# A change to a kernel

A Trainium2 kernel in raw Bass. Each change is traced through the code before it is run; then its result is given, and at the end why.

## The inputs

From the reference program:

~~~python
D_MODEL = 1024
BATCH = 1
SEQ = 1024
DEPTH = 2
DEC_BATCH = 8
DEC_SEQ = 8
PAST_LEN = 2048
PAGE_SIZE = 128
N_EVEN = (DEPTH + 1) // 2
N_ODD = DEPTH // 2
HALF_W = D_MODEL // 2
H_A = 4
DV_A = HALF_W // H_A
DK_A = DV_A // 2
RET_CHUNK = 128
RET_THETA = 10000.0
G_B = 4
DG_B = HALF_W // G_B
MLP_CHUNK = 128
H_C = 4
DK_C = 128
DV_C = HALF_W // H_C
HGRN_CHUNK = 64
HD_D = 64
HQ_D = HALF_W // HD_D
HKV_D = 2
WINDOW = 128
ROPE_THETA = 500000.0
ROT_DIM_D = HD_D // 4
N_MEM = 256
H_X = 4
HD_X = 128
D_FF = ((8 * D_MODEL // 3 + 255) // 256) * 256
CONV_W = 3
EPS = 1e-6
EVEN_SIZES = (H_A * DK_A, H_A * DK_A, H_A * DV_A, H_A * DV_A, G_B * DG_B, G_B * DG_B)
ODD_SIZES = (H_C * DK_C, H_C * DK_C, H_C * DV_C, H_C * DV_C, HQ_D * HD_D, HKV_D * HD_D, HKV_D * HD_D)
EVEN_OUT = H_A * DV_A + G_B * DG_B
ODD_OUT = H_C * DV_C + HQ_D * HD_D
kernel_name = 'hybrid_retention_gmlp_hgrn2_swa_step'
F32 = jnp.float32
~~~

The reference program's inputs, by name, type and shape:

~~~text
x_prompt: float32 [1, 1024, 1024]
x_sample: float32 [8, 8, 1024]
state_ret: float32 [1, 8, 4, 64, 128]
state_hgrn: float32 [1, 8, 4, 128, 128]
cache_swa_k: float32 [1, 8, 128, 2, 64]
cache_swa_v: float32 [1, 8, 128, 2, 64]
cache_mem_k: float32 [2, 8, 256, 4, 128]
cache_mem_v: float32 [2, 8, 256, 4, 128]
state_ffn_conv: float32 [2, 8, 2, 2816]
mem_prompt: float32 [1, 256, 1024]
norm_mix_g: float32 [2, 1024]
norm_mem_g: float32 [2, 1024]
norm_ffn_g: float32 [2, 1024]
ev_w_in: float32 [1, 1024, 2560]
ev_w_out: float32 [1, 1024, 1024]
ret_gn_g: float32 [1, 4, 128]
mlp_norm_g: float32 [1, 4, 128]
mlp_w_s: float32 [1, 4, 128, 128]
mlp_b_s: float32 [1, 4, 128]
od_w_in: float32 [1, 1024, 2816]
od_w_out: float32 [1, 1024, 1024]
hgrn_lb_logits: float32 [2, 512]
hgrn_onorm_g: float32 [1, 4, 128]
swa_qnorm_g: float32 [1, 64]
swa_knorm_g: float32 [1, 64]
swa_sinks: float32 [1, 8]
mem_w_q: float32 [2, 1024, 512]
mem_w_kv: float32 [2, 1024, 1024]
mem_qnorm_g: float32 [2, 128]
mem_knorm_g: float32 [2, 128]
mem_w_o: float32 [2, 512, 1024]
ffn_w_gate: float32 [2, 1024, 2816]
ffn_w_up: float32 [2, 1024, 2816]
ffn_conv_w: float32 [2, 3, 2816]
ffn_conv_b: float32 [2, 2816]
ffn_w_down: float32 [2, 2816, 1024]
~~~

## The kernel

This version passes the check below. Parts that the changes do not touch are left out, as marked.

~~~python
from contextlib import ExitStack
import numpy as np
import concourse.bass as bass
from concourse import mybir
F32 = mybir.dt.float32
F32R = mybir.dt.float32r
ALU = mybir.AluOpType
ACT = mybir.ActivationFunctionType
AX = mybir.AxisListType
P = 128
D = 1024
KT = D // P
SEQ, NB, NS = 1024, 8, 8
S = NB * NS
T = SEQ + S
NBLK = SEQ // P
HEADS = 4
DK_A = 64
FF = 2816
FT = FF // P
MEM = 256
WIN = 128
EPS = 1e-6
# ... lines 24 to 29 left out
    def __init__(self, sem):
        self.sem, self.base = sem, 0
    def at(self, n):
        return n + self.base
# ... lines 34 to 36 left out
    def __init__(self, sem):
        self.sem, self.n, self.term = sem, 0, None
    def now(self):
        return self.n if self.term is None else self.term + self.n
    def next(self):
        self.n += 1
        return self.now()
# ... lines 44 to 49 left out
    def __init__(self, buf=None, first=0, func=None, times=None, rows=None, residual=False, norm=None, rotate=None, into=None,
                 squares=False, heads=None, tiles=None):
        self.heads, self.tiles = heads, tiles
        self.buf, self.first, self.func, self.times, self.rows, self.residual = buf, first, func, times, rows, residual
        self.norm, self.rotate, self.into, self.squares = norm, rotate, into, squares
class Meanwhile:
    def __init__(self, vector, scalar):
        self.vector, self.scalar = vector, scalar
class Early:
    def __init__(self, loads, vector, scalar):
        self.loads, self.vector, self.scalar = loads, vector, scalar
class Lead:
    def __init__(self, srcs, gain=None, inv=None, spill=False, reload=None, arriving=None, summed=False):
        self.summed = summed
        self.srcs, self.gain, self.inv, self.spill, self.reload, self.arriving = srcs, gain, inv, spill, reload, arriving
# ... lines 65 to 69 left out
def _build(nc, io, ctx):
# ... lines 71 to 75 left out
    def count(name):
        if name not in counts:
            counts[name] = Count(sem(name))
        return counts[name]
    base = (nc.sbuf_base + 31) // 32 * 32
    slab = [0]
    def place(name, floats, dtype=F32, at=None):
# ... lines 83 to 88 left out
    X, _ = place("residual", KT * T)
    Hf, at = place("work_h", 2 * KT * T)
    HHf, _ = place("moving_hi", KT * T, F32R, at)
    HLf, _ = place("moving_lo", KT * T, F32R, at + KT * T)
    Rf, at = place("work_r", 13 * T)
    HIDH, _ = place("hidden_hi", PART * T, F32R, at)
    HIDL, _ = place("hidden_lo", PART * T, F32R, at + PART * T)
    MEMHI, _ = place("memory_hi", KT * MEM, F32R, at + 8 * T)
    MEMLO, _ = place("memory_lo", KT * MEM, F32R, at + 2048)
    Wf, at = place("work_w", 6 * D)
# ... lines 99 to 101 left out
    CST, _ = place("constants", 4 * T + 1408)
    COS, SIN, SPARE, MASK = CST[:, 0:T], CST[:, T:2 * T], tiled(CST[:, 2 * T:4 * T]), CST[:, 4 * T:4 * T + 1408]
    IDENT, ROT, ONES, ONES128, ONES64 = (place(n, P)[0] for n in ("ident", "rot", "ones1024", "ones128", "ones64"))
    GAIN, _ = place("gains", 3 * KT)
    COL, _ = place("columns", 64)
    SM, _ = place("small", 80)
    EPSC, _ = place("eps", 1)
    ONE, _ = place("one", 1)
    CENTER, _ = place("center", P)
    ctx.enter_context(nc.sbuf_tensor("slab", [P, slab[0]], F32))
    X, H, R = tiled(X), tiled(Hf), tiled(Rf)
    HH, HL, HIDH, HIDL = tiled(HHf), tiled(HLf), tiled(HIDH), tiled(HIDL)
    OT = X
    PS = ctx.enter_context(nc.psum_tensor("psum", [P, 8, 512], F32))
    OTf = X[:, :, :].rearrange("p a b -> p (a b)")
    PSf = PS[:, :, :].rearrange("p a b -> p (a b)")
    def view(flat, at, *dims):
        n = 1
        for d in dims:
            n *= d
        v = flat[:, at:at + n]
        if len(dims) == 2:
            v = v.rearrange("p (a b) -> p a b", b=dims[1])
        if len(dims) == 3:
            v = v.rearrange("p (a b c) -> p a b c", b=dims[1], c=dims[2])
        return v
    dve_own, pool_own = Chain(sem("dve_own")), Chain(sem("pool_own"))
    w_loaded = [count(f"w_loaded{s}") for s in range(2)]
    w_split = count("w_split")
# ... lines 131 to 133 left out
    loaded, stored, reloaded = count("loaded"), count("stored"), count("reloaded")
    stores = [0]
    def store(eng, dst, src):
        eng.dma_start(dst, src).then_inc(stored.sem, 16)
        stores[0] += 16
# ... lines 139 to 142 left out
            def _(pool):
                for z in zero:
                    nc.gpsimd.memset(z, 0.0).then_inc(cleared.sem, 1)
            @block.sync
            def _(sp):
                if zero:
                    sp.wait_ge(cleared.sem, cleared.at(len(zero)))
                for dst, src in pairs:
                    sp.dma_start(dst, src).then_inc(loaded.sem, 16)
                sp.wait_ge(loaded.sem, loaded.at(16 * len(pairs)))
# ... lines 153 to 175 left out
    def load_weights(sp, pick, chunks, then, o=0, all_split=False):
# ... lines 177 to 180 left out
        rounds(sp, chunks, body, start=1 if prefetched[0] else 0)
# ... lines 182 to 225 left out
    squared, square_used, summed, rooted = count("squared"), count("square_used"), count("summed"), count("rooted")
    hi_made, lo_made = count("hi_made"), count("lo_made")
    arrived = [count(f"x_arrived{q}") for q in range(KT // 2)]
    SQ, ACC = [R[:, 9, :], R[:, 10, :]], R[:, 11, :]
# ... lines 230 to 246 left out
    def sum_squares(pe, bank):
        for out, (b, w) in ((PS[:, 6, :], (0, 512)), (PS[:, 7, :], (512, 512)), (PS[:, bank, 448:512], (1024, 64))):
            last = pe.matmul(out, ONES[:, :], ACC[:, b:b + w], start=True, stop=True)
        last.then_inc(summed.sem, 1)
    def onto_residual(dve, c, s, o, squares):
        dve.wait_ge(tile_full.sem, tile_full.at(c + (o + 1)))
        for ps, a, m, rows in pieces(3 * s):
# ... lines 254 to 295 left out
    def moved_in(block, pick, kt, chunks, then, lead, split_on="gpsimd", loads=(), after_split=None, first=()):
# ... lines 297 to 316 left out
        def _(pool):
            if split_on == "gpsimd":
                split_weights(nc.gpsimd, kt, chunks, skip)
            split_ahead(pool, chunks, then)
            if after_split:
                after_split(pool)
        return skip
    def products(pe, src, kt, chunks, spans, paced=None, norm=False, turn=None, o=0, summed_before=False):
# ... lines 325 to 360 left out
    def project(pick, src, kt, chunks, to, spans=SPANS, then=None, lead=None, split_on="gpsimd",
                loads=(), meanwhile=None, zero=(), early=None):
# ... lines 363 to 414 left out
                def _(dve):
                    split_weights(nc.vector, kt, chunks, skip)
# ... lines 417 to 547 left out
            def _(pe):
                for b, (srcs, dsts) in enumerate(pairs):
                    for x, v in enumerate(srcs):
                        m = v.shape[1]
                        last = pe.transpose(PS[0:m, b, x * P:(x + 1) * P], v, IDENT[:, :])
                    last.then_inc(turned.sem, 1)
            @block.scalar
            def _(act):
                for b, (srcs, dsts) in enumerate(pairs):
                    act.wait_ge(turned.sem, turned.at(b + 1))
                    m = srcs[0].shape[1]
                    ps = PS[0:m, b, 0:len(srcs) * P].rearrange("p (j n) -> p j n", n=P)
                    for dst, c in dsts:
                        act.activation(dst, ps[:, :, c], ACT.Copy)
        turned.adds(len(pairs))
    def pieces(bank, spans=SPANS):
# ... lines 564 to 566 left out
    def cut(buf, tile, a, m, rows):
        v = buf[:, bass.ds(tile, 1), a:a + m].rearrange("p a b -> p (a b)")
        return v.rearrange("p (r b) -> p r b", r=rows) if rows > 1 else v
# ... lines 570 to 574 left out
        squared, summed, rooted = count("tile_squared"), count("tile_summed"), count("tile_rooted")
        meaned, centered, scaled, turned = count("tile_meaned"), count("tile_centered"), count("tile_scaled"), count("tile_center_made")
# ... lines 577 to 639 left out
                def _(pool):
                    for t in range(n_t):
                        pool.wait_ge(scaled.sem, scaled.at(t + 1))
                        nc.gpsimd.tensor_tensor(dsts[t], srcs[t], times[t], ALU.mult)
                        if beside:
                            beside[2](pool, t)
            if loads:
                @block.sync
                def _(sp):
                    for dst, src in loads:
                        sp.dma_start(dst, src).then_inc(loaded.sem, 16)
                    sp.wait_ge(loaded.sem, loaded.at(16 * len(loads)))
                    if beside:
                        beside[3](sp)
# ... lines 654 to 664 left out
            def _(pe):
                for t, x in enumerate(tiles):
                    if t >= 2:
                        pe.wait_ge(taken.sem, taken.at(t - 1))
                    for n, (a, m) in enumerate(SPANS):
                        last = pe.matmul(PS[:, 3 * (t % 2) + n, 0:m], ROT[:, :], x[:, a:a + m], start=True, stop=True)
                    last.then_inc(rotated.sem, 1)
            @block.gpsimd
            def _(pool):
                for t, x in enumerate(tiles):
                    pool.wait_ge(rotated.sem, rotated.at(t + 1))
                    nc.gpsimd.tensor_tensor(x, x, COS[:, :], ALU.mult).then_inc(cosined.sem, 1)
# ... lines 677 to 693 left out
        def _(sp):
            for dst, src in consts:
                sp.dma_start(dst, src).then_inc(loaded.sem, 16)
            for c in range(2):
                sp.dma_start(slot(WRAW[c], KT), chunk(io["ev_w_in"][:, 512:1024], KT, c)).then_inc(w_loaded[c].sem, 16)
            prefetched[0] = 2
            sp.wait_ge(loaded.sem, loaded.at(16 * len(consts)))
# ... lines 701 to 719 left out
    env.hi_made, env.summed, env.rooted = hi_made, summed, rooted
    env.sum_squares, env.roots, env.pass_of, env.w_split = sum_squares, roots, pass_of, w_split
    env.ONES = ONES
    env.COL = COL
    env.COS = COS
    env.CST = CST
    env.EPSC = EPSC
# ... lines 727 to 734 left out
    env.Hf = Hf
    env.IDENT = IDENT
    env.MASK = MASK
    env.ONES128 = ONES128
# ... lines 739 to 742 left out
    env.PS = PS
    env.PSf = PSf
    env.R = R
    env.ROT = ROT
    env.Rf = Rf
# ... lines 748 to 756 left out
    env.count = count
    env.cut = cut
    env.dve_own = dve_own
# ... lines 760 to 766 left out
    env.store = store
    env.stored = stored
    env.stores = stores
    env.tile_norm = tile_norm
    env.view = view
# ... lines 772 to 775 left out
    env.lo_made = lo_made
# ... lines 777 to 782 left out
    env.ACC = ACC
# ... lines 784 to 794 left out
    def run(stage, *args, **options):
        stage(*args, **options)
# ... lines 797 to 802 left out
def _layer0(nc, io, env, run):
    g = env
    X, H, OT, R, Rf, Hf, OTf, PS, PSf, view, count, P_ = g.X, g.H, g.OT, g.R, g.Rf, g.Hf, g.OTf, g.PS, g.PSf, g.view, g.count, P
    MASK, COS, SIN, COL, SM, IDENT = g.MASK, g.COS, g.SIN, g.COL, g.SM, g.IDENT
    dve_own = g.dve_own
# ... lines 808 to 818 left out
    INV = g.SPARE[:, 1, :]
    ws = [g.columns(w_in[:, 512 * i:512 * (i + 1)], KT, 4) for i in range(5)]
    out = g.columns(io["ev_w_out"], KT, 8)
    run(g.project, ws[1][0], HHL, KT, 4, To(OT, times=INV, rows=VA), then=ws[4], lead=Lead([X[:, k, :] for k in range(KT)], gain=0, inv=INV, arriving=True), loads=tables)
    run(g.project, ws[4][0], HHL, KT, 4, To(OT, func=ACT.Gelu, times=INV, rows=VB), then=ws[0])
    centered, squared, var, rooted, rows = (count(n) for n in ("gate_centered", "gate_squared", "gate_var", "gate_rooted", "gate_rows"))
# ... lines 825 to 851 left out
        act.activation(inv, inv, ACT.Sqrt, scale=1.0 / P, bias=g.EPSC[:, 0:1]).then_inc(rooted.sem, 1)
    run(g.project, ws[0][0], HHL, KT, 4, To(R, 0, times=INV, rotate=(g.ROT, COS, SIN, OT[:, 0, :])), then=ws[2])
    run(g.project, ws[2][0], HHL, KT, 4, To(OT, 0, func=ACT.Silu, times=INV), then=ws[3], meanwhile=Meanwhile([center_rows, scale_rows, gain_rows], root_rows))
    for c in (centered, squared, var, rooted, rows):
        c.adds(1)
    run(g.project, ws[3][0], HHL, KT, 4, To(OT, 4, func=ACT.Gelu, times=INV), then=out)
# ... lines 858 to 864 left out
    def retention():
# ... lines 866 to 870 left out
        with nc.Block() as block:
            @block.tensor
            def _(pe):
# ... lines 874 to 885 left out
                for j, (a, m) in enumerate(TOK):
                    AT, KD, QD = bufs(j)
# ... lines 888 to 911 left out
            def _(dve):
                dve.memset(STATE[0], 0.0).then_inc(s_ready.sem, 1)
                def operands(j):
                    a, m = TOK[j]
                    b = 6 * (j % 2)
                    AT, KD, QD = bufs(j)
# ... lines 918 to 944 left out
            def _(act):
                for j, (a, m) in enumerate(TOK):
                    act.wait_ge(o_ready.sem, o_ready.at(j + 1))
                    act.activation(H[:, 0:4, a:a + m], PS[:, 3, :].rearrange("p (h n) -> p h n", n=P)[:, :, 0:m], ACT.Copy).then_inc(o_out.sem, 1)
# ... lines 949 to 951 left out
    def new_sample_states():
        spread, made, updated = count("spread"), count("states_made"), count("states_updated")
        VBD = view(Rf, 0, 2, NB, 256)
        KD = view(COS[:, :], 512, 2, P)
# ... lines 956 to 968 left out
            def _(pe):
                for pr in range(2):
                    pe.wait_ge(spread.sem, spread.at(pr + 1))
                    for c in range(4):
                        pe.matmul(PS[:, pr * 4 + c, :], KD[0:S, pr, :], VBD[0:S, pr, 2 * c:2 * c + 2, :].rearrange("p a b -> p (a b)"), start=True, stop=True).then_inc(made.sem, 1)
# ... lines 974 to 1003 left out
    def mix_bias(dve, t):
# ... lines 1005 to 1008 left out
        for j in steps[t]:
            a, m = TOK[j]
            dve.wait_ge(mixed.sem, mixed.at(j + 1))
            ps, tmp = PS[:, 6 + j % 2, :].rearrange("p (g t) -> p g t", t=P), mix_room(j)
# ... lines 1013 to 1026 left out
    def keep_chunk(sp):
        g.store(sp, io["chunk_v_sample"], VB[0:S, 8, :])
        sp.wait_ge(g.stored.sem, g.stored.at(g.stores[0]))
# ... lines 1030 to 1033 left out
        beside=(mix_product, mix_bias, mix_gate, keep_chunk))
    mixed.adds(9)
    mix_taken.adds(9)
# ... lines 1037 to 1043 stand in the diff
    last_turned = count("att_last_turned")
    n = len(units)
    outs, k = [], 0
    for u in units:
        k += u.last
        outs.append(k)
    def probs(u):
        return view(room, (u % 2) * 1024, 4, 256) if units[u].G > 1 else view(room, (u % 2) * 1024, 1, 256)
    def turned_probs(u):
        return view(room, 2048 + (u % 2) * 1024, 2, 4, P)
    def stat(u, k):
        return SM[:, (u % 2) * 32 + 4 * k:(u % 2) * 32 + 4 * k + 4]
# ... lines 1056 to 1058 left out
    with nc.Block() as block:
        @block.tensor
        def _(pe):
            def scores(u):
# ... lines 1063 to 1074 left out
            def outputs(u):
# ... lines 1076 to 1094 left out
        def _(dve):
            def peak(u):
# ... lines 1097 to 1100 left out
                if x.mask is not None:
                    if u >= 2:
                        dve.wait_ge(turned.sem, turned.at(u - 1))
                    p = probs(u)[0:r, :, 0:x.W]
                    dve.tensor_tensor(p, s, x.mask, ALU.add).then_inc(dve_own.sem, 1)
                    dve.wait_ge(dve_own.sem, dve_own.next())
                    s = p
# ... lines 1108 to 1114 stand in the diff
                    dve.wait_ge(dve_own.sem, dve_own.next())
                    last = dve.tensor_tensor(df, nm, x.sink, ALU.subtract)
                last.then_inc(peaked.sem, 1)
            def norm(u):
# ... lines 1119 to 1122 left out
                if x.sink is not None:
                    dve.tensor_tensor(l, l, es, ALU.add).then_inc(dve_own.sem, 1)
                    dve.wait_ge(dve_own.sem, dve_own.next())
                dve.reciprocal(inv, l).then_inc(dve_own.sem, 1)
                dve.wait_ge(dve_own.sem, dve_own.next())
# ... lines 1128 to 1135 left out
        def _(act):
            def place(u):
                if units[u].last:
                    act.wait_ge(out_ready.sem, out_ready.at(u + 1))
                    units[u].place(act, 6 + units[u].bank).then_inc(out_taken.sem, 1)
            for u in range(n + 2):
                if u < n:
                    x = units[u]
                    r = x.rows
                    act.wait_ge(peaked.sem, peaked.at(u + 1))
                    if u >= 2:
# ... lines 1147 to 1153 stand in the diff
                    last.then_inc(exped.sem, 1)
                if 1 <= u <= n:
# ... lines 1156 to 1164 left out
                if u >= 2:
                    place(u - 2)
            if turned_last:
# ... lines 1168 to 1181 stand in the diff
    def scalar(act):
        act.activation(g.view(g.MEMHI, 0, KT, MEM), MT, ACT.Copy).then_inc(halved.sem, 1)
# ... lines 1184 to 1186 left out
    return Early([(MT, io["memT"].rearrange("(k p) m -> p k m", p=P)),
                  (g.COL[:, 8:9], io["mem_knorm_g"][l]), (g.COL[:, 9:10], io["mem_qnorm_g"][l])], vector, scalar)
def _memory(nc, io, env, run, l):
    g = env
# ... lines 1191 to 1212 stand in the diff
        def raw(c):
            if c < 4:
# ... lines 1215 to 1221 left out
        with nc.Block() as block:
            @block.sync
            def _(sp):
                def fetch(c):
                    sp.wait_ge(w_split.sem, w_split.at(c - 1))
                    dst, src = raw(c)
# ... lines 1228 to 1241 left out
            def _(pool):
                for c in range(4, 8):
                    pool.wait_ge(w_loaded[c % 2].sem, loads_done(c))
                    pool.wait_ge(full.sem, full.at(c - 1))
                    if c == 4:
                        pool.wait_ge(w_split.sem, w_split.at(4))
# ... lines 1248 to 1250 left out
                pool.wait_ge(w_split.sem, w_split.at(12))
                g.halve(nc.gpsimd, 0, 4)
            @block.tensor
            def _(pe):
# ... lines 1255 to 1260 stand in the diff
                    for k in range(KT):
                        last = g.pass_of(pe, PS[:, 3 * (c % 2), 0:MEM], (hi[:, k, :], lo[:, k, :]), (MTH[:, k, :], MTL[:, k, :]), k, KT)
                    last.then_inc(full.sem, 1)
                def query_chunk(c):
                    ready(c)
                    hi, lo = g.slot(g.WHI[c % 2], KT), g.slot(g.WLO[c % 2], KT)
                    if c == 4:
                        for k in range(KT):
                            pe.wait_ge(lo_made.sem, lo_made.at(k + 1))
# ... lines 1270 to 1275 left out
                    last.then_inc(full.sem, 1)
                def value_chunk(c):
# ... lines 1278 to 1283 stand in the diff
                        for mt in range(2):
                            a = slice(mt * P, mt * P + P)
                            last = g.pass_of(pe, PS[:, mt, :], (MTH[:, k, a], MTL[:, k, a]), (hi[:, k2, :], lo[:, k2, :]), k, KT)
# ... lines 1287 to 1302 stand in the diff
                last.then_inc(ksummed.sem, 1)
                query_chunk(5)
                pe.wait_ge(krooted.sem, krooted.at(1))
                sum_queries(0)
                query_chunk(6)
                sum_queries(1)
# ... lines 1309 to 1317 stand in the diff
                def raise_weights(c):
                    act.wait_ge(w_loaded[c % 2].sem, loads_done(c))
                    act.wait_ge(full.sem, full.at(c - 1))
                    act.activation(g.WHI[c % 2][:, 0:1024], g.WRAW[c % 2][:, 0:1024], ACT.Copy).then_inc(raised.sem, 1)
                def raise_tile(t):
# ... lines 1323 to 1344 stand in the diff
                raise_weights(3)
                for t in range(4, KT):
                    raise_tile(t)
                act.wait_ge(free.sem, free.at(4))
                act.activation(KSQ, KEYS, ACT.Square).then_inc(ksquared.sem, 1)
# ... lines 1350 to 1367 stand in the diff
                    dve.wait_ge(raised.sem, raised.at(c if c < 4 else c - 4))
                    dve.tensor_tensor(g.WLO[c % 2][:, 0:1024], g.WRAW[c % 2][:, 0:1024], g.WHI[c % 2][:, 0:1024].bitcast(F32), ALU.subtract).then_inc(w_split.sem, 1)
                def lower_tile(t):
                    dve.wait_ge(hi_made.sem, hi_made.at(t + 1))
                    dve.scalar_tensor_tensor(g.HL[:, t, :], X[:, t, :], g.GAIN[:, KT + t:KT + t + 1], g.HH[:, t, :].bitcast(F32), ALU.mult, ALU.subtract).then_inc(lo_made.sem, 1)
                def take_keys(c):
                    dve.wait_ge(full.sem, full.at(c + 1))
                    dve.tensor_copy(KEYS[:, c * MEM:(c + 1) * MEM], PS[:, 3 * (c % 2), 0:MEM]).then_inc(free.sem, 1)
# ... lines 1376 to 1426 stand in the diff
        a = j * P
        def scores(pe, ps):
            for h in range(HEADS):
                last = pe.matmul(ps[:, h, :], Q[:, h, a:a + P], MK[:, h, :], start=True, stop=True)
            return last
        def outputs(pe, pt, bank):
            for h in range(HEADS):
                for kt in range(2):
                    last = pe.matmul(PS[:, bank, h * P:(h + 1) * P], MV[:, kt, h * P:(h + 1) * P], pt[:, kt, h, :], start=(kt == 0), stop=(kt == 1))
# ... lines 1436 to 1442 stand in the diff
        def scores(pe, ps):
            pe.wait_ge(keys_in[bt].sem, keys_in[bt].at(16))
            for h in range(HEADS):
# ... lines 1446 to 1448 left out
        def outputs(pe, pt, bank):
            pe.wait_ge(values_in[bt].sem, values_in[bt].at(16))
            for h in range(HEADS):
                for kt in range(2):
                    for b in range(4):
                        last = pe.matmul(PS[32 * b:32 * b + 32, bank, h * P:(h + 1) * P], pt[:, kt, h, 32 * b:32 * b + 32], VC[:, 2 * b + kt, h * P:(h + 1) * P],
                                         start=(kt == 0), stop=(kt == 1))
# ... lines 1456 to 1462 stand in the diff
        last.then_inc(turned.sem, 1)
    def place_samples(act, bt):
        for b in range(4):
# ... lines 1466 to 1482 stand in the diff
def _feed_forward(nc, io, env, run, l):
    g = env
    X, H, OT, R, OTf, PS, view, count, dve_own = g.X, g.H, g.OT, g.R, g.OTf, g.PS, g.view, g.count, g.dve_own
    GW = 2 + SEQ + NB * (2 + NS)
    GATE = [g.CST[:, i * GW:(i + 1) * GW] for i in range(2)]
    CONV = [g.CST[:, 2 * GW + i * T:2 * GW + (i + 1) * T] for i in range(2)]
    at = 2 * GW + 2 * T
    PAST, TAPS = (dst for dst, src in _conv_loads(g, io, l))
    KEEP = view(g.CST, at + FT * 20, FT, 18)
    INV = R[:, 12, :]
    parts, o = [], 0
    for first in range(0, FT, PART):
# ... lines 1495 to 1500 left out
        for first, tiles, o_hidden, o_down in parts:
            ws.append((_gate_and_up(g, io, l, first, tiles), KT, o_hidden))
            ws.append((g.columns(io["ffn_w_down"][l, first * P:(first + tiles) * P, :], tiles, 8), tiles, o_down))
        last = g.columns(io["od_w_in"][:, 1024:1536], KT, 4) if l == 0 else None
        return [(w, kt, o, (ws[i + 1][0] if i + 1 < len(ws) else last)) for i, (w, kt, o) in enumerate(ws)]
    def feed_forward():
        convolved, gelued, made = count("ff_convolved"), count("ff_gelued"), count("ff_made")
        full, free = g.tile_full, g.tile_free
# ... lines 1509 to 1511 left out
        with nc.Block() as block:
# ... lines 1513 to 1524 left out
            def _(pool):
                for i, ((pick, chunks), kt, o, then) in enumerate(steps()):
                    g.split_weights(nc.gpsimd, kt, chunks, skip if i == 0 else True, o)
                    g.split_ahead(pool, chunks, then, o)
            @block.tensor
            def _(pe):
                def tile_halved(k):
                    pe.wait_ge(g.lo_made.sem, g.lo_made.at(k + 1))
                for first, tiles, o_hidden, o_down in parts:
                    def tile_made(k):
                        pe.wait_ge(made.sem, made.at(first + k + 1))
                    g.products(pe, (g.HH, g.HL), KT, 2 * tiles, SPANS, None if first else tile_halved, o=o_hidden, summed_before=not first)
                    g.products(pe, (g.HIDH, g.HIDL), tiles, 8, SPANS, tile_made, o=o_down)
            @block.scalar
            def _(act):
                g.lead_scalar(act, lead)
                with act.Fori(0, FT // 2) as i:
                    for t in range(2):
                        act.wait_ge(convolved.sem, convolved.at(i * 2 + (t + 1)))
                        act.activation(CONV[t], CONV[t], ACT.Gelu).then_inc(gelued.sem, 1)
                if l == 0:
                    g.rounds(act, 8, lambda c, s, i: g.square_residual(act, c, parts[-1][3]))
            def hidden_tile(dve, i, t, first, o):
                G, C = GATE[t], CONV[t]
# ... lines 1549 to 1571 left out
                keep = KEEP[:, bass.ds(f, 1), :].rearrange("p a b -> p (a b)")
# ... lines 1573 to 1612 left out
    at = 2 * (2 + SEQ + NB * (2 + NS)) + 2 * T
# ... lines 1614 to 1617 left out
def _layer1(nc, io, env, run):
    g = env
    X, H, OT, R, Rf, Hf, OTf, PS, PSf, view, count = g.X, g.H, g.OT, g.R, g.Rf, g.Hf, g.OTf, g.PS, g.PSf, g.view, g.count
    MASK, COS, SIN, COL, SM, IDENT, SPARE = g.MASK, g.COS, g.SIN, g.COL, g.SM, g.IDENT, g.SPARE
    dve_own = g.dve_own
# ... lines 1623 to 1649 left out
            def _(act):
                act.wait_ge(peaked.sem, peaked.at(1))
                act.activation(COL[:, 16:24], COL[:, 16:24], ACT.Exp).then_inc(exped.sem, 1)
# ... lines 1653 to 1655 left out
    INV = SPARE[:, 1, :]
    ws = [g.columns(w_in[:, 512 * i:512 * (i + 1)], KT, 4) for i in range(5)]
    run(g.project, ws[2][0], HHL, KT, 4, To(OT, times=INV, rows=IC), then=ws[0], lead=Lead([X[:, k, :] for k in range(KT)], gain=0, inv=INV, spill=True, summed=True))
    run(g.project, ws[0][0], HHL, KT, 4, To(R, 0, func=ACT.Silu, times=INV), then=ws[1])
    run(g.project, ws[1][0], HHL, KT, 4, To(R, 4, func=ACT.Sigmoid, times=INV))
# ... lines 1661 to 1666 left out
    HALF = P // 2
# ... lines 1668 to 1673 left out
    def hgrn(h):
# ... lines 1675 to 1677 left out
        logged, forgot, keyed, summed = (count("hg_" + n) for n in ("logged", "forgot", "keyed", "summed"))
# ... lines 1679 to 1688 left out
        with nc.Block() as block:
# ... lines 1690 to 1856 left out
            def _(pe):
# ... lines 1858 to 1862 left out
                def score(lv):
# ... lines 1864 to 1866 left out
                    for j, (a, m) in enumerate(TOK if tokens(lv) == T else TOK[:-1]):
                        ps = PS[:, lv % 2, j * HALF:(j + 1) * HALF] if j < NBLK else PS[0:S, 2 + lv % 2, 0:S // 2]
# ... lines 1869 to 1892 left out
                def outputs():
# ... lines 1894 to 1945 left out
    KD, V = R[:, 8, :], R[:, 9, :]
    VD = view(Rf, T, 9, 2, P)
    KC, VC = view(Rf, T + 2304, NB, WIN), view(Rf, T + 3328, NB, 2, P)
    QZ, QC = view(Rf, T + 5376, 2, 4, P), view(Rf, T + 6400, 2, P)
    BAND, SMASK = view(MASK[:, :], 0, MEM), view(MASK[:, :], MEM, 2, 192)
# ... lines 1951 to 1967 left out
    def spread_queries():
        with nc.Block() as block:
            @block.vector
            def _(dve):
                dve.tensor_scalar(COL[:, 40:50], COL[:, 40:50], -1.0, None, ALU.mult).then_inc(dve_own.sem, 1)
                dve.wait_ge(dve_own.sem, dve_own.next())
                for bt in range(2):
                    for b in range(4):
                        a = SEQ + (bt * 4 + b) * NS
                        src = OT[:, 4:8, a:a + NS]
                        dve.tensor_copy(QC[:, bt, b * 32:(b + 1) * 32].rearrange("p (i t) -> p i t", t=NS), src)
                        dve.tensor_copy(QZ[:, bt, b, b * 32:(b + 1) * 32].rearrange("p (i t) -> p i t", t=NS), src)
    run(spread_queries)
    def prompt_unit(j, s):
        a = j * P
        first = a if j == 0 else a - P
        W = a + P - first
        r = slice(64 * s, 64 * s + 64)
        def scores(pe, ps):
# ... lines 1987 to 1989 left out
        def outputs(pe, pt, bank):
# ... lines 1991 to 1995 left out
        def place(act, bank):
            return act.activation(OT[:, 4:8, a:a + P], PS[:, bank, :].rearrange("p (i n) -> p i n", n=P), ACT.Copy)
        mask = BAND[:, MEM - W:MEM].unsqueeze(1).to_broadcast([P, 4, W])
        return Unit(P, 4, W, [(x, P) for x in range(0, W, P)], scores, outputs, place, j % 2, s == 0, s == 1, mask, SINK[:, 4 * s:4 * s + 4])
    def sample_unit(bt, s):
        r = slice(64 * s, 64 * s + 64)
        def scores(pe, ps):
# ... lines 2003 to 2005 left out
        def outputs(pe, pt, bank):
# ... lines 2007 to 2011 left out
        def place(act, bank):
            a = SEQ + bt * 32
            return act.activation(OT[:, 4:8, a:a + 32].rearrange("p i (b t) -> p i b t", t=NS),
# ... lines 2015 to 2036 stand in the diff
    half = rot // 2
    inv = (np.float32(theta) ** (-np.arange(half, dtype=np.float32) / np.float32(half))).astype(np.float32)
    pos = np.concatenate([np.arange(SEQ), np.tile(2048 + np.arange(NS), NB)]).astype(np.float32)
# ... lines 2040 to 2048 left out
def _retention_tables():
    scale = DK_A ** -0.5
# ... lines 2051 to 2175 left out
~~~

## The check

Each version is built for the chip and then run in the instruction-level simulator with its race detector on. The run must end, and the outputs must be finite and agree with the reference within bounds. A version can fail by a data race, a semaphore race, a deadlock, NaN or inf, wrong values, a read of memory that it has not written, or a refusal by the build. The simulator fills memory that was never written with NaN and refuses most reads of bytes that still belong to an earlier tile.

## Change 1, to the kernel above

~~~diff
--- before.py
+++ after.py
@@ -1037,7 +1037,7 @@
     causal.adds(2)
     run(g.project, out[0], HHL, KT, 8, To(residual=True, squares=True), then=g.columns(io["mem_w_kv"][0], KT, 8), lead=Lead([OT[:, t, :] for t in range(KT)], reload=io["xT"]),
         early=_memory_early(g, io, 0))
-def _attend(nc, g, units, scale, room, turned_last=None):
+def _attend(nc, g, units, scale, room, turned_last=None, keep=()):
     count, PS, view, Hf, SM, dve_own = g.count, g.PS, g.view, g.Hf, g.SM, g.dve_own
     scored, peaked, exped, normed, turned, pt_ready, out_ready, out_taken = (count("att_" + n) for n in (
         "scored", "peaked", "exped", "normed", "turned", "pt_ready", "out_ready", "out_taken"))
@@ -1108,7 +1108,9 @@
                 mx, nm, df = stat(u, 0)[0:r, 0:x.G], stat(u, 1)[0:r, 0:x.G], stat(u, 2)[0:r, 0:x.G]
                 dve.tensor_reduce(mx, s, AX.X, ALU.max).then_inc(dve_own.sem, 1)
                 dve.wait_ge(dve_own.sem, dve_own.next())
-                if x.sink is None:
+                if x.scales is not None:
+                    last = dve.tensor_tensor(nm, mx, x.scales[1], ALU.mult)
+                elif x.sink is None:
                     last = dve.tensor_scalar(nm, mx, -scale, None, ALU.mult)
                 else:
                     dve.scalar_tensor_tensor(nm, mx, -scale, x.sink, ALU.mult, ALU.min).then_inc(dve_own.sem, 1)
@@ -1147,7 +1149,8 @@
                         act.wait_ge(turned.sem, turned.at(u - 1))
                     for q in range(x.G):
                         src = ps_scores(u)[0:r, q, 0:x.W] if x.mask is None else probs(u)[0:r, q, 0:x.W]
-                        last = act.activation(probs(u)[0:r, q, 0:x.W], src, ACT.Exp, bias=stat(u, 1)[0:r, q:q + 1], scale=scale,
+                        last = act.activation(probs(u)[0:r, q, 0:x.W], src, ACT.Exp, bias=stat(u, 1)[0:r, q:q + 1],
+                                              scale=scale if x.scales is None else x.scales[0][:, q:q + 1],
                                               accum_out=stat(u, 4)[0:r, q:q + 1])
                     if x.sink is not None:
                         last = act.activation(stat(u, 3)[0:r, 0:x.G], stat(u, 2)[0:r, 0:x.G], ACT.Exp)
@@ -1168,14 +1171,20 @@
                 for i in range(2):
                     act.wait_ge(last_turned.sem, last_turned.at(i + 1))
                     turned_last[1](act, i)
+        if keep:
+            @block.sync
+            def _(sp):
+                for dst, src in keep:
+                    g.store(sp, dst, src)
+                sp.wait_ge(g.stored.sem, g.stored.at(g.stores[0]))
     last_turned.adds(2 if turned_last else 0)
     for c in (scored, peaked, exped, normed, turned, pt_ready, out_ready):
         c.adds(n)
     out_taken.adds(outs[-1])
 class Unit:
-    def __init__(self, rows, G, W, keys, scores, outputs, place, bank, first=True, last=True, mask=None, sink=None):
+    def __init__(self, rows, G, W, keys, scores, outputs, place, bank, first=True, last=True, mask=None, sink=None, scales=None):
         self.rows, self.G, self.W, self.keys, self.scores, self.outputs, self.place = rows, G, W, keys, scores, outputs, place
-        self.bank, self.first, self.last, self.mask, self.sink = bank, first, last, mask, sink
+        self.bank, self.first, self.last, self.mask, self.sink, self.scales = bank, first, last, mask, sink, scales
 def _memory_early(g, io, l):
     MT = g.view(g.Rf, 4096, KT, MEM)
     halved = g.count("memory_halved")
@@ -1191,22 +1200,24 @@
     X, R, Rf, Hf, PS, PSf, view, COL, CST = g.X, g.R, g.Rf, g.Hf, g.PS, g.PSf, g.view, g.COL, g.CST
     MK, MV = view(Rf, 0, HEADS, MEM), view(Rf, 1024, 2, 512)
     MTH, MTL = view(g.MEMHI, 0, KT, MEM), view(g.MEMLO, 0, KT, MEM)
-    Q, OUT, INV = R[:, 4:8, :], R[:, 9:13, :], R[:, 12, :]
-    QSQ, QROOT = CST[:, 0:T], CST[:, T:2 * T]
+    Q, OUT = R[:, 4:8, :], R[:, 9:13, :]
+    QSQ, ROWS, QSS = [CST[:, 0:SEQ], CST[:, 3200:3200 + SEQ]], CST[:, 4288:5312], view(Rf, 12 * T, HEADS, S)
+    SCALE, NEGATIVE, VAR = (view(CST, 5568 + 40 * i, NBLK + 2, HEADS) for i in range(3))
+    XS, XMEAN, SPREAD = view(CST, 5312, 2, 4, 32), CST[:, 5688:5698], view(CST, 2 * T + 768, 2, 4, 32)
     KEYS, KSQ, KROOT = CST[:, 2 * T:2 * T + 1024], CST[:, 0:1024], CST[:, T:T + 1024]
     STAGE = [CST[:, 4096 + 512 * bt:4608 + 512 * bt] for bt in range(2)]
     w_kv, w_q, w_o = io["mem_w_kv"][l], io["mem_w_q"][l], g.columns(io["mem_w_o"][l], 4, 8)
     keys_in, values_in = [g.count(f"memory_keys{bt}") for bt in range(2)], [g.count(f"memory_values{bt}") for bt in range(2)]
-    RANGES = [(0, 512), (512, 512), (1024, 64)]
     def caches(bt):
         b = slice(4 * bt, 4 * bt + 4)
         return [(view(Hf, bt * 8192, 16, MEM), io["cache_mem_kT"][l, b].rearrange("b h d m -> d (b h) m")),
                 (view(Hf, bt * 8192 + 4096, 8, 512), io["cache_mem_v"][l, b].rearrange("b (k p) n -> p (b k) n", p=P))]
     def project_memory():
         w_split, w_loaded, full, free = g.w_split, g.w_loaded, g.tile_full, g.tile_free
-        summed, rooted, hi_made, lo_made, dve_own = g.summed, g.rooted, g.hi_made, g.lo_made, g.dve_own
+        hi_made, lo_made, dve_own = g.hi_made, g.lo_made, g.dve_own
         raised, ksquared, ksummed, krooted = (g.count("mem_" + n) for n in ("w_raised", "keys_squared", "keys_summed", "keys_rooted"))
-        qsquared, qsummed, qrooted, qnormed = (g.count("mem_" + n) for n in ("q_squared", "q_summed", "q_rooted", "q_normed"))
+        qsquared, qsummed, qkept, qturned = (g.count("mem_" + n) for n in ("q_squared", "q_summed", "q_kept", "q_turned"))
+        spread, meaned, varied, rooted = (g.count("mem_" + n) for n in ("samples_spread", "x_meaned", "q_varied", "q_rooted"))
         skip = g.ahead[0]
         assert skip
         g.ahead[0] = True
@@ -1255,6 +1266,8 @@
                 def ready(c):
                     pe.wait_ge(w_split.sem, w_split.at(c + 1))
                     pe.wait_ge(free.sem, free.at(c - 1))
+                    if c >= 6:
+                        pe.wait_ge(qsquared.sem, qsquared.at(c - 5))
                 def key_chunk(c):
                     ready(c)
                     hi, lo = g.slot(g.WHI[c % 2], KT), g.slot(g.WLO[c % 2], KT)
@@ -1278,6 +1291,7 @@
                     pe.wait_ge(w_split.sem, w_split.at(c + 1))
                     if c == 8:
                         pe.wait_ge(free.sem, free.at(7))
+                        pe.wait_ge(qsquared.sem, qsquared.at(3))
                     hi, lo = (b[c % 2][:, 0:1024].rearrange("p (k n) -> p k n", n=512) for b in (g.WHI, g.WLO))
                     for k2 in range(2):
                         k = 2 * (c - 8) + k2
@@ -1287,16 +1301,29 @@
                     last.then_inc(full.sem, 1)
                 def sum_queries(t):
                     pe.wait_ge(qsquared.sem, qsquared.at(t + 1))
-                    for q, (b, w) in enumerate(RANGES):
-                        n = 3 * t + q
-                        if n >= 2:
-                            pe.wait_ge(qrooted.sem, qrooted.at(n - 1))
-                        pe.matmul(PS[:, 6 + n % 2, 0:w], g.ONES128[:, :], QSQ[:, b:b + w], start=True, stop=True).then_inc(qsummed.sem, 1)
-                g.sum_squares(pe, 5)
+                    for n in range(2):
+                        last = pe.matmul(PS[32 * t:32 * t + 32, 6 + n, :], g.ONES128[:, 0:32], QSQ[t % 2][:, n * 512:(n + 1) * 512], start=True, stop=True)
+                    last.then_inc(qsummed.sem, 1)
+                def sum_samples():
+                    for t in range(HEADS):
+                        last = pe.matmul(PS[32 * t:32 * t + 32, 2, 0:S], g.ONES128[:, 0:32], QSS[:, t, :], start=True, stop=True)
+                    last.then_inc(qsummed.sem, 1)
+                def mean_tokens():
+                    pe.wait_ge(spread.sem, spread.at(1))
+                    for j in range(NBLK + 2):
+                        block = g.ACC[:, j * P:(j + 1) * P] if j < NBLK else XS[:, j - NBLK].rearrange("p a b -> p (a b)")
+                        last = pe.matmul(PS[:, 2, S + j:S + j + 1], block, g.ONES[:, 0:1], start=True, stop=True)
+                    last.then_inc(meaned.sem, 1)
+                def turn_sums():
+                    pe.wait_ge(qkept.sem, qkept.at(1))
+                    pe.wait_ge(free.sem, free.at(8))
+                    for j in range(NBLK + 2):
+                        block = ROWS[:, j * P:(j + 1) * P] if j < NBLK else SPREAD[:, j - NBLK].rearrange("p a b -> p (a b)")
+                        last = pe.transpose(PS[:, 3 + j // 4, (j % 4) * P:(j % 4 + 1) * P], block, g.IDENT[:, :])
+                    last.then_inc(qturned.sem, 1)
                 for c in range(4):
                     key_chunk(c)
                 query_chunk(4)
-                pe.wait_ge(rooted.sem, rooted.at(1))
                 pe.wait_ge(ksquared.sem, ksquared.at(1))
                 for i in range(2):
                     last = pe.matmul(PS[:, 6 + i, :], g.ONES128[:, :], KSQ[:, i * 512:(i + 1) * 512], start=True, stop=True)
@@ -1309,9 +1336,12 @@
                 query_chunk(7)
                 sum_queries(2)
                 value_chunk(8)
+                sum_queries(3)
+                sum_samples()
+                mean_tokens()
                 value_chunk(9)
-                sum_queries(3)
                 value_chunk(10)
+                turn_sums()
                 value_chunk(11)
             @block.scalar
             def _(act):
@@ -1323,22 +1353,15 @@
                     act.activation(g.HH[:, t, :], X[:, t, :], ACT.Copy, scale=g.GAIN[:, KT + t:KT + t + 1]).then_inc(hi_made.sem, 1)
                 def square_query(t):
                     act.wait_ge(free.sem, free.at(4 + t + 1))
-                    if t:
-                        act.wait_ge(qsummed.sem, qsummed.at(3 * t))
-                    act.activation(QSQ, R[:, 4 + t, :], ACT.Square).then_inc(qsquared.sem, 1)
-                def root_query(t):
-                    for q, (b, w) in enumerate(RANGES):
-                        n = 3 * t + q
-                        if q == 0 and t:
-                            act.wait_ge(qnormed.sem, qnormed.at(t))
-                        act.wait_ge(qsummed.sem, qsummed.at(n + 1))
-                        act.activation(QROOT[:, b:b + w], PS[:, 6 + n % 2, 0:w], ACT.Sqrt, bias=g.EPSC[:, 0:1]).then_inc(qrooted.sem, 1)
+                    if t >= 2:
+                        act.wait_ge(qsummed.sem, qsummed.at(t - 1))
+                    b = 3 * (t % 2)
+                    act.activation(QSQ[t % 2][:, 0:768].rearrange("p (a b) -> p a b", b=384), PS[:, b:b + 2, 0:384], ACT.Square)
+                    act.activation(QSQ[t % 2][:, 768:SEQ], PS[:, b + 2, 0:256], ACT.Square)
+                    act.activation(QSS[:, t, :], PS[:, b + 2, 256:320], ACT.Square).then_inc(qsquared.sem, 1)
                 raise_weights(1)
                 raise_tile(0)
                 raise_tile(1)
-                act.wait_ge(summed.sem, summed.at(1))
-                act.activation(INV[:, 0:1024].rearrange("p (a b) -> p a b", b=512), PS[:, 6:8, :], ACT.Sqrt, bias=g.EPSC[:, 0:1])
-                act.activation(INV[:, 1024:T], PS[:, 5, 448:512], ACT.Sqrt, bias=g.EPSC[:, 0:1]).then_inc(rooted.sem, 1)
                 raise_weights(2)
                 raise_tile(2)
                 raise_tile(3)
@@ -1350,18 +1373,20 @@
                 act.wait_ge(ksummed.sem, ksummed.at(1))
                 act.activation(KROOT.rearrange("p (a b) -> p a b", b=512), PS[:, 6:8, :], ACT.Sqrt, bias=g.EPSC[:, 0:1]).then_inc(krooted.sem, 1)
                 square_query(0)
-                act.wait_ge(qnormed.sem, qnormed.at(0) + 1)
-                root_query(0)
                 square_query(1)
-                root_query(1)
                 square_query(2)
-                root_query(2)
                 raise_weights(8)
                 raise_weights(9)
                 square_query(3)
                 raise_weights(10)
-                root_query(3)
+                act.wait_ge(qsummed.sem, qsummed.at(5))
+                act.wait_ge(meaned.sem, meaned.at(1))
+                act.activation(ROWS.rearrange("p (a b) -> p a b", b=512), PS[:, 6:8, :], ACT.Copy)
+                act.activation(SPREAD, PS[:, 2, 0:S].rearrange("p (a b) -> p a b", b=32).unsqueeze(2).to_broadcast([P, 2, 4, 32]), ACT.Copy).then_inc(qkept.sem, 1)
                 raise_weights(11)
+                act.wait_ge(varied.sem, varied.at(1))
+                act.activation(VAR, VAR, ACT.Sqrt).then_inc(rooted.sem, 1)
+                act.activation(XMEAN[:, 0:1], g.EPSC[:, 0:1], ACT.Exp)
             @block.vector
             def _(dve):
                 def lower_weights(c):
@@ -1376,51 +1401,53 @@
                 def take_query(t):
                     dve.wait_ge(full.sem, full.at(4 + t + 1))
                     for ps, a, m, rows in g.pieces(3 * (t % 2)):
-                        last = dve.tensor_tensor(g.cut(R, 4 + t, a, m, rows), ps, INV[:, a:a + m].rearrange("p (r b) -> p r b", r=rows) if rows > 1 else INV[:, a:a + m], ALU.mult)
+                        last = dve.tensor_scalar(g.cut(R, 4 + t, a, m, rows), ps, COL[:, 9:10], None, ALU.mult)
                     last.then_inc(free.sem, 1)
-                def norm_query(t):
-                    dve.wait_ge(qrooted.sem, qrooted.at(3 * t + 3))
-                    dve.reciprocal(QROOT, QROOT).then_inc(dve_own.sem, 1)
-                    dve.wait_ge(dve_own.sem, dve_own.next())
-                    dve.scalar_tensor_tensor(R[:, 4 + t, :], R[:, 4 + t, :], COL[:, 9:10], QROOT, ALU.mult, ALU.mult).then_inc(qnormed.sem, 1)
                 lower_weights(1)
                 lower_tile(0)
                 lower_tile(1)
                 take_keys(0)
                 lower_weights(2)
-                dve.wait_ge(rooted.sem, rooted.at(1))
-                dve.reciprocal(INV, INV).then_inc(dve_own.sem, 1)
-                dve_own.next()
                 lower_tile(2)
+                lower_tile(3)
                 take_keys(1)
                 lower_weights(3)
-                for t in range(3, KT):
+                for t in range(4, KT):
                     lower_tile(t)
                     if t == 5:
                         take_keys(2)
                 take_keys(3)
+                dve.tensor_copy(XS, g.ACC[:, SEQ:T].rearrange("p (a b) -> p a b", b=32).unsqueeze(2).to_broadcast([P, 2, 4, 32])).then_inc(spread.sem, 1)
+                take_query(0)
                 dve.wait_ge(krooted.sem, krooted.at(1))
                 dve.reciprocal(KROOT, KROOT).then_inc(dve_own.sem, 1)
                 dve.wait_ge(dve_own.sem, dve_own.next())
-                dve.scalar_tensor_tensor(Rf[:, 0:1024], KEYS, COL[:, 8:9], KROOT, ALU.mult, ALU.mult).then_inc(qnormed.sem, 1)
-                take_query(0)
-                norm_query(0)
+                dve.scalar_tensor_tensor(Rf[:, 0:1024], KEYS, COL[:, 8:9], KROOT, ALU.mult, ALU.mult)
                 take_query(1)
-                norm_query(1)
                 take_query(2)
-                norm_query(2)
+                dve.wait_ge(w_split.sem, w_split.at(8))
                 lower_weights(8)
+                lower_weights(9)
                 take_query(3)
-                lower_weights(9)
                 lower_weights(10)
-                norm_query(3)
+                dve.wait_ge(qkept.sem, qkept.at(1))
+                dve.tensor_scalar(XMEAN, PS[:, 2, S:S + NBLK + 2], EPS, EPS * EPS, ALU.mult, ALU.add).then_inc(dve_own.sem, 1)
+                dve.wait_ge(dve_own.sem, dve_own.next())
                 lower_weights(11)
+                dve.wait_ge(qturned.sem, qturned.at(1))
+                sums = PSf[:, 3 * 512:3 * 512 + (NBLK + 2) * P].rearrange("p (j h i) -> p j h i", h=HEADS, i=32)[:, :, :, 0]
+                dve.tensor_tensor(VAR, sums, XMEAN.unsqueeze(2).to_broadcast([P, NBLK + 2, HEADS]), ALU.add).then_inc(varied.sem, 1)
+                dve.wait_ge(rooted.sem, rooted.at(1))
+                dve.reciprocal(VAR, VAR).then_inc(dve_own.sem, 1)
+                dve.wait_ge(dve_own.sem, dve_own.next())
+                dve.tensor_scalar(SCALE, VAR, HD_X ** -0.5, None, ALU.mult)
+                dve.tensor_scalar(NEGATIVE, VAR, -HD_X ** -0.5, None, ALU.mult)
                 dve.wait_ge(full.sem, full.at(12))
                 dve.tensor_copy(MV, PS[:, 0:2, :]).then_inc(free.sem, 4)
         g.counted(12)
         g.prefetched[0] = 2
-        for c, n in ((hi_made, KT), (lo_made, KT), (summed, 1), (rooted, 1), (raised, 7), (ksquared, 1), (ksummed, 1), (krooted, 1),
-                     (qsquared, 4), (qsummed, 12), (qrooted, 12), (qnormed, 5)):
+        for c, n in ((hi_made, KT), (lo_made, KT), (raised, 7), (ksquared, 1), (ksummed, 1), (krooted, 1), (qsquared, 4), (qsummed, 5),
+                     (qkept, 1), (qturned, 1), (spread, 1), (meaned, 1), (varied, 1), (rooted, 1)):
             c.adds(n)
     run(project_memory)
     def prompt_unit(j):
@@ -1436,7 +1463,7 @@
             return last
         def place(act, bank):
             return act.activation(OUT[:, :, a:a + P], PS[:, bank, :].rearrange("p (h n) -> p h n", n=P), ACT.Copy)
-        return Unit(P, HEADS, MEM, [(0, P), (P, P)], scores, outputs, place, j % 2)
+        return Unit(P, HEADS, MEM, [(0, P), (P, P)], scores, outputs, place, j % 2, scales=(SCALE[:, j, :], NEGATIVE[:, j, :]))
     def sample_unit(bt, bank):
         KC, VC = view(Hf, bt * 8192, 16, MEM), view(Hf, bt * 8192 + 4096, 8, 512)
         a = SEQ + 32 * bt
@@ -1456,7 +1483,7 @@
             return last
         def place(act, bank):
             return act.activation(STAGE[bt], PS[:, bank, :], ACT.Copy)
-        return Unit(P, HEADS, MEM, [(0, P), (P, P)], scores, outputs, place, bank)
+        return Unit(P, HEADS, MEM, [(0, P), (P, P)], scores, outputs, place, bank, scales=(SCALE[:, NBLK + bt, :], NEGATIVE[:, NBLK + bt, :]))
     def turn_samples(pe, bt, turned):
         for h in range(HEADS):
             last = pe.transpose(PS[:, 4 + bt, h * P:(h + 1) * P], STAGE[bt][:, h * P:(h + 1) * P], g.IDENT[:, :])
@@ -1466,17 +1493,10 @@
             a = SEQ + 32 * bt + NS * b
             act.activation(OUT[:, :, a:a + NS], PS[:, 4 + bt, :].rearrange("p (h n) -> p h n", n=P)[:, :, 40 * b:40 * b + NS], ACT.Copy)
     run(_attend, nc, g, [prompt_unit(j) for j in range(NBLK)] + [sample_unit(0, 0), sample_unit(1, 1)], HD_X ** -0.5, CST,
-        turned_last=(turn_samples, place_samples))
+        turned_last=(turn_samples, place_samples),
+        keep=[(io["mem_kT_prompt"][l].rearrange("h d m -> d h m"), MK), (io["mem_v_prompt"][l].rearrange("(k p) n -> p k n", p=P), MV)])
     for c in (*keys_in, *values_in):
         c.adds(16)
-    def keep_memory():
-        with nc.Block() as block:
-            @block.sync
-            def _(sp):
-                g.store(sp, io["mem_kT_prompt"][l].rearrange("h d m -> d h m"), MK)
-                g.store(sp, io["mem_v_prompt"][l].rearrange("(k p) n -> p k n", p=P), MV)
-                sp.wait_ge(g.stored.sem, g.stored.at(g.stores[0]))
-    run(keep_memory)
     run(g.project, w_o[0], (g.HH, g.HL), 4, 8, To(residual=True, squares=True), then=_gate_and_up(g, io, l, 0, PART), lead=Lead([OUT[:, h, :] for h in range(HEADS)]),
         loads=_conv_loads(g, io, l))
 HD_X = 128
@@ -2015,22 +2035,15 @@
                                   PS[:, bank, 0:P].rearrange("p (b i t) -> p i b t", i=4, t=NS), ACT.Copy)
         return Unit(P, 1, WIN + S, [(0, WIN), (WIN, S)], scores, outputs, place, bt, s == 0, s == 1,
                     SMASK[:, bt, :].unsqueeze(1), SINKR[:, s:s + 1])
+    window = [(io["swa_kT_prompt"], KD[:, SEQ - WIN:SEQ]),
+              (io["swa_kT_sample"][:, :, WIN - NS:WIN], KD[:, SEQ:T].rearrange("p (b t) -> p b t", t=NS)),
+              (io["swa_kT_sample"][:, :, 0:WIN - NS], KC[:, :, NS:WIN])]
+    for s in range(2):
+        c = slice(64 * s, 64 * s + 64)
+        window += [(io["swa_v_prompt"][:, c], VD[:, NBLK - 1, s, c]), (io["swa_v_sample"][0:WIN - NS, :, c], VC[NS:WIN, :, s, c]),
+                   (io["swa_v_new"][:, c], VD[0:S, 8, s, c])]
     run(_attend, nc, g, [prompt_unit(j, s) for j in range(NBLK) for s in range(2)] + [sample_unit(bt, s) for bt in range(2) for s in range(2)],
-        64 ** -0.5, Hf)
-    def keep_window():
-        with nc.Block() as block:
-            @block.sync
-            def _(sp):
-                g.store(sp, io["swa_kT_prompt"], KD[:, SEQ - WIN:SEQ])
-                g.store(sp, io["swa_kT_sample"][:, :, WIN - NS:WIN], KD[:, SEQ:T].rearrange("p (b t) -> p b t", t=NS))
-                g.store(sp, io["swa_kT_sample"][:, :, 0:WIN - NS], KC[:, :, NS:WIN])
-                for s in range(2):
-                    c = slice(64 * s, 64 * s + 64)
-                    g.store(sp, io["swa_v_prompt"][:, c], VD[:, NBLK - 1, s, c])
-                    g.store(sp, io["swa_v_sample"][0:WIN - NS, :, c], VC[NS:WIN, :, s, c])
-                    g.store(sp, io["swa_v_new"][:, c], VD[0:S, 8, s, c])
-                sp.wait_ge(g.stored.sem, g.stored.at(g.stores[0]))
-    run(keep_window)
+        64 ** -0.5, Hf, keep=window)
     run(g.project, out[0], HHL, KT, 8, To(residual=True, squares=True), then=g.columns(io["mem_w_kv"][1], KT, 8), lead=Lead([OT[:, t, :] for t in range(KT)], reload=io["yT"]),
         early=_memory_early(g, io, 1))
 def _rope_tables(heads, dim, rot, theta):
~~~

### Trace

1. The hunks in order.
 - `_attend` gains `keep=()`.
 - The vector side gets a branch for `x.scales`, and the Exp takes a per-row `scale`.
 - `_attend` gets an optional SP function that stores `keep`; `Unit` gains `scales`.
 - `_memory` has new CST/Rf regions (two QSQ, ROWS, QSS, SCALE, NEGATIVE, VAR, XS, XMEAN, SPREAD). INV and QROOT go.
 - PE: `ready` has a `qsquared` wait for c>=6. `sum_queries` writes one quadrant per head in banks 6,7. `sum_samples` and `mean_tokens` use bank 2, and `turn_sums` uses banks 3-5.
 - ACT squares straight from PSUM, then copies ROWS and SPREAD and takes the root of VAR.
 - DVE: `take_query` multiplies by COL 9, tiles and weights are reordered, and the scale arithmetic is new.
 - `keep_memory` and `keep_window` become `keep` lists.

2. Space in CST (4·1088+1408 = 5760 floats).
 - QSQ[0] 0..1024, KROOT 1088..2112, KEYS 2176..3200, SPREAD 2944..3200.
 - QSQ[1] 3200..4224, ROWS 4288..5312, XS 5312..5568.
 - SCALE 5568..5608, NEGATIVE 5608..5648, VAR 5648..5688, XMEAN 5688..5698.
 - The attention room takes 0..4096 and STAGE 4096..5120, so SCALE and NEGATIVE survive it. MASK (4352 up) is overwritten, but the feed-forward GATE/CONV/PAST/KEEP regions already reach 5224 in the same slab. `_conv_loads` runs only after attention.
 - In Rf, QSS is 13056..13312, ACC 11968..13056, MEMHI 8704..10752 and Q 4352..8704: disjoint.

3. SPREAD overlaps KEYS. Could ACT write it while DVE still reads KEYS in `scalar_tensor_tensor(Rf[:, 0:1024], KEYS, ...)`, which lost its increment? DVE is a strict FIFO, and the later `take_query(1)` increments `free`. ACT passes `free.at(6)` in `square_query(1)`, long before SPREAD. `take_query` likewise carries its increment only on the last piece. Ordered.

4. Algebra. Formerly q·INV was normalised: q·INV/sqrt(mean(q²)·INV²+EPS). That equals q/sqrt(mean(q²)+EPS·(mean(x²)+EPS)). The new line forms `EPS*m + EPS*EPS` and adds the head sum. ACT squares PSUM, before the COL 9 gain, as the norm needs. The factor 128^-0.5 goes into SCALE, and NEGATIVE·max gives the bias. Values agree, assuming ONES128 holds 1/128 and ONES 1/1024, as their names and old uses imply.

5. Layout of squares. The piece banks hold 384+384+320 columns. Two banks of 384 fill 0..768, 256 columns fill 768..1024, and columns 256..320 are the 64 samples. `[P,2,384]` matches `PS[:, b:b+2, 0:384]`.

6. Rows. Head t is written to partitions 32t..32t+31 of banks 6,7, with M=32 from `ONES128[:, 0:32]`. Each matmul has `start=True` and nothing accumulates, so clearing bits costs nothing. Quadrant starts 0/32/64/96 match the column-tile rule. ROWS then has head h in rows 32h.., and after transposing, `(j h i)` with i=0 picks column 32h. Ten blocks of 128 span PSUM banks 3, 4 and half of 5, exactly the 1280 columns of `sums`.

7. Do the sample rows match? The sample output uses rows `32 * b:32 * b + 32` and placement picks `40 * b`, so row 32b+i is query token i. SPREAD and XS replicate 32 tokens four times, in the order `[2,4,32]`. Column 32·copy+i is token i for every copy. Matches.

8. `mean_tokens`: the stationary operand is a 128×128 token block, the moving one `ONES[:, 0:1]`, and the output is `[128 tokens, 1]` at column 64+j. Columns 64..73 of bank 2 are read as `S:S + NBLK + 2`. ACC was already read by PE in this block with no wait, so it was complete at entry. XS is guarded by `spread`.

9. PSUM reuse.
 - Chunk 6 (banks 0-2) waits free 5 and qsquared 1; chunk 7 (banks 3-5) waits free 6 and qsquared 2.
 - Value chunk 8 (banks 0,1) waits free 7 and qsquared 3.
 - ACT's square waits free 5+t, so it never reads beside DVE.
 - Banks 6,7: the key sums are rooted before `sum_queries(0)` through `krooted`.
 - Bank 2: PE writes it after qsquared 4, ACT reads after `meaned`, and DVE reads after `qkept`, so the two readers do not collide.
 - Banks 3-5: `turn_sums` waits free 8, and `qkept` implies square 3 is done.

10. QSQ reuse: t=2 waits qsummed 1, t=3 waits qsummed 2. KSQ shares QSQ[0], and ACT has passed `ksummed`. Closed.

11. Deadlock walk, first half. DVE's `lower_tile(3)` before `take_keys(1)` needs hi_made 4. ACT reaches tile 3 after `raise_weights(2)`, which needs full 1. DVE then takes query 0 (full 5) and waits `krooted`. PE has issued chunk 4 and, with ksquared 1, the key sums. ACT roots them. Chunk 5 needs free 4, already reached.

12. Second half.
 - `take_query(2)` needs full 7; chunk 6 needs free 5 and qsquared 1. ACT gives square 0 after `krooted`.
 - `raise_weights(8)` needs full 7. `raise_weights(9)` needs full 8, and chunk 7 needs only free 6 and qsquared 2.
 - DVE lowers 8 and 9 at raised 4 and 5, then takes query 3 (free 8), which square 3 needs.
 - PE value 8 needs split 9; sum 3, samples and means give qsummed 5 and meaned.
 - ACT's raise 10 needs full 9, then it copies. DVE's lower 10 needs raised 6.
 - Value 9 gives full 10 for raise 11. Value 10 needs split 11, then `turn_sums`, qturned, varied, rooted. Value 11 needs split 12, issued before DVE's `qturned` wait. No cycle.

13. `w_split` has two producers, Pool for 4-7 and the next stage's first chunk, DVE for 1-3 and 8-11. Could DVE's increment stand in for Pool's chunk 7? The removed norm chain held that back; the new `dve.wait_ge(w_split.sem, w_split.at(8))` does so now. Overwriting WLO[1] for chunk 9 is safe because `raise_weights(9)` waited full 8.

14. Same-engine reads. XMEAN is waited through `dve_own` before VAR. The reciprocal of VAR is waited before SCALE and NEGATIVE. ACT's dummy Exp into XMEAN follows `varied`, so DVE has finished reading it. The Trainium skill's VectorE page warns that consecutive DVE ops do not order a read after write; each such pair carries a wait.

15. Counts: qsummed 4+1=5, qsquared 4, raised 7, free 4+4+4=12. Every new semaphore gets one increment and `adds(1)`. The shared `summed` and `rooted` lose both increment and `adds`, so their bases stay consistent.

16. Operands: `sums` is the only PSUM input of its `tensor_tensor`. The broadcasts have three free dims, the ACT scale is `[P,1]` like GAIN elsewhere, and PSUM outputs are fp32. Other units have `scales=None` and keep the old path.

17. Stores beside attention. MK and MV (Rf 0..2048) are read only, since `place` writes R 9..12 and STAGE. In layer 1 the sources KD, VD, KC, VC are in Rf, while attention writes Hf, SM and OT. SP waits for the cumulative `stored` count, as before. The arrival waits of the window caches stand in left-out lines; the printed lines show no in-attention wait for them.

18. No fault is found. The riskiest new access is DVE lowering weights 8 and 9 before `take_query(3)`, closed by `w_split.at(8)` and by the `full` wait inside `raise_weights`. Next is the PSUM squaring, closed by the `qsquared` waits in `ready` and `value_chunk` and by the `qkept` wait in `turn_sums`. The forecast is a pass, with a residue of doubt over the left-out window loads.

Verdict before the run: it passes the check (chance of passing: 87 in 100).

### Result

The version passed the check. It also gave the right result on a Trainium2 chip.

## Why change 1 passed

A near version failed with a semaphore race:

~~~text
SemaphoreRace: DVE (I-4002) increments semaphore 104:w_split from 52 to 53 and is not ordered after SP (I-3343)'s wait for it >= 52, which can be met by Pool (I-3379) (incremented it to 52) and also by this update: on hardware the wait may pass after either.
~~~

From that version to this one:

~~~diff
--- before.py
+++ after.py
@@ -1426,4 +1426,5 @@
                 take_query(1)
                 take_query(2)
+                dve.wait_ge(w_split.sem, w_split.at(8))
                 lower_weights(8)
                 lower_weights(9)
~~~

The weak place is `w_split`: Pool raises it for chunks 4 to 7, DVE for 1 to 3 and 8 to 11. The message has DVE taking it from 52 to 53 while SP's wait for 52 can be met by Pool or by that same update. By the code this is likely `lower_weights(8)`, the ninth split (base 44), against `fetch(9)`, which runs `sp.wait_ge(w_split.sem, w_split.at(c - 1))`, so `at(8)` is 52.

In the old code `norm_query(2)` stood before `lower_weights(8)`. It needed the sums of query 2, which PE issues after `query_chunk(7)`, and that chunk waits for `w_split.at(8)`. The change removes this chain. What remains before the split is `take_query(2)` with full 7 and `raise_weights(8)`, also full 7. Both follow chunk 6, so neither shows that Pool split chunk 7.

`dve.wait_ge(w_split.sem, w_split.at(8))` restores the order: DVE cannot add until Pool has brought the count to 52. It is the only line in which the near version differs. The deciding rule: an increment that a `wait_ge` did not count, and that could meet it in place of one that it counted, must be ordered after that wait or after the increments that it counted. The run on the chip gave the right result with the line in place; the near version on a chip is not run.

The trace in hindsight. Step 13 decided it: it named the two producers, the removed norm chain and the new `w_split.at(8)` wait. It did not name SP's `fetch(9)`, the wait that the message shows.

Two details are false. Step 12 says that chunk 7 "needs only free 6 and qsquared 2"; `ready(7)` also waits for `w_split.at(8)`, Pool's split of chunk 7, which closes no cycle. Step 16 says "The broadcasts have three free dims"; that holds for SPREAD and XS, but the broadcast of XMEAN is `[P, NBLK + 2, HEADS]`, two free dims. The totals qsummed 5 and free 12, and KEEP ending at 5224, stand.

Step 4 assumed the values of ONES128 and ONES, and step 17 left open the arrival of the window caches, whose lines are left out. The pass and the correct chip result settle both for these inputs.

To carry over. When a reordering removes waits between two engines that increment one semaphore, check that the second engine's first increment is still ordered after the first engine's last one, or after every wait that it could otherwise meet early, and look at every other engine that waits for that count.
